# A change to a kernel

A Trainium2 kernel in raw Bass. Each change is traced through the code before it is run; then its result is given, and at the end why.

## The inputs

From the reference program:

~~~python
D_MODEL = 1024
BATCH = 1
SEQ = 256
DEPTH = 2
DEC_BATCH = 8
DEC_SEQ = 1
PAST_LEN = 1024
PAGE_SIZE = 128
N_EVEN = (DEPTH + 1) // 2
N_ODD = DEPTH // 2
MIX_WIDTH = D_MODEL
CONV_CH = MIX_WIDTH // 2
CONV_GROUPS = 8
CONV_W = 3
SGU_CH = MIX_WIDTH // 2
SGU_GROUPS = 4
SGU_GROUP_CH = SGU_CH // SGU_GROUPS
CHUNK = 128
N_HEADS = 16
HEAD_DIM = MIX_WIDTH // N_HEADS
N_KV_HEADS = 4
GROUP = N_HEADS // N_KV_HEADS
ROPE_DIM = HEAD_DIM // 4
ROPE_THETA = 500000.0
IDX_HEADS = 8
IDX_DIM = 64
IDX_ROPE_DIM = IDX_DIM // 4
TOPK_MAX = 256
Q_BLOCK = 64
D_FF = 256 * ((8 * D_MODEL // 3 + 255) // 256)
N_EXPERTS = 8
TOP_K = 2
D_EXPERT = D_MODEL
ALPHA = (2 * DEPTH) ** 0.25
BETA = (8 * DEPTH) ** -0.25
LN_EPS = 1e-5
EVEN_IN = 3 * CONV_CH + 2 * SGU_CH
EVEN_SPLITS = [CONV_CH, 2 * CONV_CH, 3 * CONV_CH, 3 * CONV_CH + SGU_CH]
Q_END = N_HEADS * HEAD_DIM
K_END = Q_END + N_KV_HEADS * HEAD_DIM
V_END = K_END + N_KV_HEADS * HEAD_DIM
QI_END = V_END + IDX_HEADS * IDX_DIM
~~~

The reference program's inputs, by name, type and shape:

~~~text
x_prompt: float32 [1, 256, 1024]
x_sample: float32 [8, 1, 1024]
cache_k: float32 [1, 80, 128, 4, 64]
cache_v: float32 [1, 80, 128, 4, 64]
cache_kidx: float32 [1, 80, 128, 64]
state_conv: float32 [1, 8, 2, 512]
page_table: int32 [8, 8]
ln1_g: float32 [2, 1024]
ln1_b: float32 [2, 1024]
ln2_g: float32 [2, 1024]
ln2_b: float32 [2, 1024]
w_in_even: float32 [1, 1024, 2560]
conv_w: float32 [1, 3, 512]
sgu_ln_g: float32 [1, 512]
sgu_ln_b: float32 [1, 512]
sgu_w: float32 [1, 4, 128, 128]
sgu_b: float32 [1, 4, 128]
w_out_even: float32 [1, 1024, 1024]
ffn_w1: float32 [1, 1024, 2816]
ffn_w3: float32 [1, 1024, 2816]
ffn_w2: float32 [1, 2816, 1024]
w_in_odd: float32 [1, 1024, 2120]
w_out_odd: float32 [1, 1024, 1024]
router_w: float32 [1, 1024, 8]
router_b: float32 [1, 8]
moe_w1: float32 [1, 8, 1024, 1024]
moe_w3: float32 [1, 8, 1024, 1024]
moe_w2: float32 [1, 8, 1024, 1024]
~~~

## The kernel

This version passes the check below. Parts that the changes do not touch are left out, as marked.

~~~python
from contextlib import ExitStack
import numpy as np
import concourse.bass as bass
from concourse import mybir
F32 = mybir.dt.float32
I32 = mybir.dt.int32
U32 = mybir.dt.uint32
ALU = mybir.AluOpType
ACT = mybir.ActivationFunctionType
AX = mybir.AxisListType.X
P = 128
D = 1024
KD = D // P
TP, TS = 256, 8
T = TP + TS
CH = 512
# ... lines 17 to 22 stand in the diff
RUN = 8
TOPK_P, TOPK_S = 64, 256
ALPHA = 4.0 ** 0.25
# ... lines 26 to 28 left out
NSLOT = 6
NB = 4
V_LN1G, V_LN1B, V_LN2G, V_LN2B, V_SG, V_SB, V_CW, NVEC = 0, 16, 32, 48, 64, 68, 72, 84
QI, KI, KK, VV, QQ = 0, 4, 5, 7, 9
ROPED = [QI, QI + 1, QI + 2, QI + 3, KI, KK, KK + 1] + [QQ + c for c in range(KD)]
class Count:
    def __init__(self, sem):
        self.sem, self.base, self.k, self.phase = sem, 0, 0, 0
    def inc(self, ins, by=1):
        ins.then_inc(self.sem, by)
        self.k += by
        return self.base + self.k
    def enter(self, i, per):
        self.start, self.per = self.base + self.k, per
        self.base, self.k, self.phase = self.start + i * per, 0, self.start
    def leave(self, n):
        assert self.k == self.per, (self.k, self.per)
        self.base, self.k = 0, self.start + n * self.per
        self.phase = 0
# ... lines 48 to 54 stand in the diff
        ctx.enter_context(nc.allow_non_contiguous_dma(reason="small tables and packed vectors"))
        def sb(name, shape, dt=F32):
            return ctx.enter_context(nc.sbuf_tensor(name, shape, dt))
        def sem(name):
            return ctx.enter_context(nc.semaphore(name))
        slot = [sb(f"slot{i}", [P, 4096]) for i in range(NSLOT)]
        xT = sb("xT", [P, KD, T])
        rT = sb("rT", [P, KD, T])
        sqT = sb("sqT", [P, KD, T])
# ... lines 64 to 72 stand in the diff
        one8 = sb("one8", [8, P])
        vecraw = sb("vecraw", [NVEC, P])
        vec = sb("vec", [P, NVEC])
# ... lines 76 to 78 left out
        silu = sb("silu", [P, 2, T])
        eps = sb("eps", [P, 1])
# ... lines 81 to 87 left out
        kvs = sb("kvs", [8, 512])
        kit = sb("kit", [P, 3, 64])
        wit = sb("wit", [P, 2, 8])
# ... lines 91 to 104 stand in the diff
        zext = scr[:, 0:4 * 258].rearrange("p (c t) -> p c t", c=4)
        vtok = scr[:, 1040:2064].rearrange("p (t c) -> p t c", t=2)
        wsT = scr[:, 3072:3584].rearrange("p (g i) -> p g i", g=4)
# ... lines 108 to 119 left out
        S = [scr[:, 2048 + 1024 * i:3072 + 1024 * i].rearrange("p (u h s) -> p u h s", u=2, h=2) for i in range(2)]
# ... lines 121 to 130 left out
        lgS = scr[:, 0:1152]
        SS = scr[:, 3072:3072 + 1032]
        bSS = scr[:, 4112:4112 + 1032]
# ... lines 134 to 142 stand in the diff
        slab_in = [sem(f"slab_in{s}") for s in range(NSLOT)]
        pool_consts, causal_w = sem("pool_consts"), sem("causal_w")
        group_done = sem("group_done")
# ... lines 146 to 152 stand in the diff
        z_done, z_t, z_copied = sem("z_done"), sem("z_t"), sem("z_copied")
        rot_done, roped = sem("rot_done"), sem("roped")
        tok_t, tok_copied = sem("tok_t"), sem("tok_copied")
        dots_done, rel_done, rel_used = sem("dots_done"), sem("rel_done"), sem("rel_used")
        sc_causal, bias_done, bias_causal = sem("sc_causal"), sem("bias_done"), sem("bias_causal")
        lg_done, lg_read, exp_done, prob_done = sem("lg_done"), sem("lg_read"), sem("exp_done"), sem("prob_done")
# ... lines 159 to 163 left out
        wib_in, wib_done, sdots, srel_done = sem("wib_in"), sem("wib_done"), sem("sdots"), sem("srel_done")
        score_done, new_masked, row_t, row_done = sem("score_done"), sem("new_masked"), sem("row_t"), sem("row_done")
        row_masked, mask_wide, mask_copied = sem("row_masked"), sem("mask_wide"), sem("mask_copied")
        k_in = [sem(f"k_in{i}") for i in range(2)]
        v_in = [sem(f"v_in{i}") for i in range(2)]
        qbd_done, k_t, k_copied = sem("qbd_done"), sem("k_t"), sem("k_copied")
# ... lines 170 to 182 stand in the diff
        EIN_ORDER = (4, 1, 2, 3, 0)
        G_EIN = KD
        G_MIX = G_EIN + 20
        G_EOUT = G_MIX + 4
        G_UP = G_EOUT + KD
# ... lines 188 to 196 stand in the diff
            return v[:, 0], v[:, 1]
        @block.sync
        def _(sp):
            last = [None] * NSLOT
# ... lines 201 to 218 left out
            before = [last[s] for s in S_UP]
# ... lines 220 to 232 left out
            before = [last[s] for s in S_DOWN]
# ... lines 234 to 262 left out
            def load_expert(s, e):
                if s < 4:
                    for v, w in zip(up_views(s), (moe_w1[0], moe_w3[0])):
                        src = w[bass.ds(e, 1), :, 256 * s:256 * s + 256]
                        load(s, v, src.rearrange("e (k p) n -> p (e k) n", p=P))
                else:
                    src = moe_w2[0][bass.ds(e, 1), :, 512 * (s - 4):512 * (s - 4) + 512]
                    load(s, slab(s, KD, 512), src.rearrange("e (k p) n -> p (e k) n", p=P))
# ... lines 271 to 279 left out
            sp.dma_start(kv(k_p), ktv[:, :, 0:256]).then_inc(kv_stored, 16)
            sp.dma_start(kv(v_p), ktv[:, :, 256:512]).then_inc(kv_stored, 16)
            sp.dma_start(ki_p[0, 0].rearrange("(t p) d -> p t d", p=P), kit[:, 0:2, :]).then_inc(kv_stored, 16)
            sp.dma_start(k_s[0, :, 0].rearrange("b h d -> b (h d)"), kvs[:, 0:256]).then_inc(kv_stored, 16)
            sp.dma_start(v_s[0, :, 0].rearrange("b h d -> b (h d)"), kvs[:, 256:512]).then_inc(kv_stored, 16)
            sp.dma_start(ki_s[0, :, 0], kit[0:8, 2, :]).then_inc(kv_stored, 16)
# ... lines 286 to 300 stand in the diff
        def _(pool):
            pool.memset(ones[:], 1.0 / D).then_inc(pool_consts, 1)
# ... lines 303 to 309 stand in the diff
                             (vecraw[16:32], ln1_b.rearrange("l (c p) -> (l c) p", p=P)),
                             (vecraw[32:48], ln2_g.rearrange("l (c p) -> (l c) p", p=P)),
                             (vecraw[48:64], ln2_b.rearrange("l (c p) -> (l c) p", p=P)),
# ... lines 313 to 332 left out
            pool.affine_select(out=wsr, in_=wsr, pattern=[[0, 4], [-1, P]], compare_op=ALU.is_ge, fill=0.0,
                               base=0, channel_multiplier=1).then_inc(causal_w, 1)
            pool.dma_start(conv_s[0, :, 0, :], str_[1:16:2, :]).then_inc(state_stored, 16)
            pool.wait_ge(idx_done, 1)
            kirows = cache_kidx[0].rearrange("n (r s) d -> (n r) (s d)", s=RUN)
            krows = cache_k[0].rearrange("n (r s) h d -> (n r) (s h d)", s=4)
# ... lines 339 to 348 stand in the diff
                pool.indirect_dma_start(out=dst, out_offset=None, in_=vrows,
                                        in_offset=off(0, b)).then_inc(v_in[b % 2], 16)
            for b in range(2):
                gather_ki(b)
            pool.wait_ge(x_ready, 4 + 2 * KD)
# ... lines 354 to 369 left out
            pool.affine_select(out=sc9, in_=sc9, pattern=[[-1, 8]], compare_op=ALU.is_equal, fill=NEG,
                               base=0, channel_multiplier=1).then_inc(new_masked, 1)
            for u in range(2, 2 * TS):
                pool.wait_ge(k_t, 2 * (u - 1))
                gather_k(u)
# ... lines 375 to 380 stand in the diff
            loads = [Count(s) for s in slab_in]
            got = [0]
            def arrived(s, by=16):
                loads[s].k += by
                pe.wait_ge(slab_in[s], loads[s].base + loads[s].k)
            def bank():
                g = done.base + done.k
                if done.phase + done.k >= NB:
                    pe.wait_ge(group_free, g - (NB - 1))
                return ps[(done.phase + done.k) % NB]
            def group(lhs, rhs, n, m=P):
                out = bank()[0:m, 0:T]
                for k in range(n):
                    mm = pe.matmul(out, lhs(k), rhs(k), start=(k == 0), stop=(k == n - 1))
                done.inc(mm)
            def stats(c, n, src, sq, ready):
                if c == 0 and got[0]:
                    pe.wait_ge(var_done, got[0])
                pe.wait_ge(*ready)
                squares[0] += 1
                pe.wait_ge(sq_done, squares[0])
                pe.matmul(ps[4][:, 0:T], ones[:], src[:, c, :], start=(c == 0), stop=(c == n - 1))
                mm = pe.matmul(ps[5][:, 0:T], ones[:], sq[:, c, :], start=(c == 0), stop=(c == n - 1))
                if c == n - 1:
                    mm.then_inc(stats_done, 1)
                    got[0] += 1
            squares = [0]
# ... lines 408 to 420 left out
            for c in range(KD):
                b = bank()
                for t in range(2):
                    pe.transpose(b[:, P * t:P * t + P], xtok[:, t, P * c:P * c + P], ident)
# ... lines 425 to 431 stand in the diff
            mm.then_inc(even_t, 1)
            for g in range(4):
                mm = pe.transpose(ps[7][:, P * g:P * g + P], wsr[:, g, :], ident)
            mm.then_inc(even_t, 1)
            pe.wait_ge(group_free, KD)
# ... lines 437 to 466 left out
            def up(s, xin):
                arrived(s, 32)
                for j in range(2):
                    for v in up_views(s):
                        group(lambda k: v[:, k, P * j:P * j + P], xin, KD)
# ... lines 472 to 533 left out
            for u in range(4):
                t, c0 = u // 2, 2 * (u % 2)
                L = P * (t + 1)
# ... lines 537 to 544 left out
            def logits(u):
                t, c0 = u // 4, 2 * (u % 4)
                L = P * (t + 1)
# ... lines 548 to 672 left out
            pe.wait_ge(x_ready, 4 + 3 * KD)
            for t in range(3):
                m = P if t < 2 else 8
                out = ps[6][0:m, 8 * t:8 * t + 8]
                for k in range(KD):
# ... lines 678 to 719 stand in the diff
            def squares(n, src, ready):
                for c in range(n):
                    act.wait_ge(ready[0], ready[1] + c + 1)
                    act.activation(sqT[:, c, :], src[:, c, :], ACT.Square).then_inc(sq_done, 1)
            def norm(n, dst, src, g, b):
                norms[0] += 1
                act.wait_ge(var_done, norms[0])
                act.activation(rstd[:], var[:], ACT.Sqrt, bias=eps[:, 0:1]).then_inc(std_done, 1)
                for c in range(n):
                    cen[0] += 1
                    act.wait_ge(centred, cen[0])
                    act.activation(dst[:, c, :], src[:, c, :], ACT.Identity, scale=vec[:, g + c:g + c + 1],
                                   bias=vec[:, b + c:b + c + 1]).then_inc(x_ready, 1)
            def silus(n, g0, first):
                for m in range(n):
                    act.wait_ge(group_done, g0 + 2 * m + 1)
                    act.wait_ge(group_free, g0 + 2 * m - 2)
                    act.activation(silu[:, m % 2, :], ps[(first + 2 * m) % NB][:, 0:T], ACT.Silu).then_inc(silu_done, 1)
# ... lines 738 to 744 stand in the diff
            with act.Fori(0, 2) as i:
                silus(10, G_UP + 20 * i, G_UP % NB)
# ... lines 747 to 752 stand in the diff
            for u in range(4):
                L = P * (u // 2 + 1)
# ... lines 755 to 761 left out
            def exps(u):
                L = P * (u // 4 + 1)
                for half in range(2):
                    act.wait_ge(lg_read, 2 * u + half + 1)
                    for c in range(2):
                        col = 4 * (u % 2) + 2 * half + c
                        row_ = S[u % 2][:, half, c, 0:L]
                        ins = act.activation(row_, row_, ACT.Exp, bias=stat[:, col:col + 1],
# ... lines 770 to 812 left out
            act.activation(SS, SS, ACT.Exp, bias=st8[:, 0:1], accum_out=st8[:, 1:2]).then_inc(sexp_done, 1)
            act.wait_ge(spt_done, 1)
            for a in range(2):
                act.copy(PTs[:, 4 * a:4 * a + 4, :].rearrange("p r q -> p (r q)"), ps[a][:, :]).then_inc(spt_copied, 1)
            act.copy(PTs[0:8, 8, :], ps[6][0:8, 0:P]).then_inc(spt_copied, 1)
            squares(KD, rT, (group_free, G_OOUT))
# ... lines 819 to 830 stand in the diff
            chain = Count(dchain)
            free = Count(group_free)
            norms = [0]
            def mark(ins):
                return chain.inc(ins)
            def link(ins):
                dve.wait_ge(dchain, chain.inc(ins))
            def filled(ahead=0):
                dve.wait_ge(group_done, free.base + free.k + 1 + ahead)
                return ps[(free.phase + free.k + ahead) % NB]
# ... lines 841 to 844 left out
            def norm(n, src):
                norms[0] += 1
                scale = float(KD // n)
                dve.wait_ge(stats_done, norms[0])
                link(V.tensor_scalar(mean[:], ps[4][:, 0:T], scale, None, ALU.mult))
                link(V.tensor_tensor(var[:], mean[:], mean[:], ALU.mult))
                V.scalar_tensor_tensor(out=var[:], in0=ps[5][:, 0:T], scalar=scale, in1=var[:],
                                       op0=ALU.mult, op1=ALU.subtract).then_inc(var_done, 1)
                dve.wait_ge(std_done, norms[0])
                link(V.reciprocal(rstd[:], rstd[:]))
                at = [mark(V.tensor_tensor(src[:, 0, :], src[:, 0, :], mean[:], ALU.subtract))]
                for c in range(n):
                    if c + 1 < n:
# ... lines 858 to 863 stand in the diff
            V.tensor_copy(vec[:], ps[6][:, 0:NVEC])
            V.tensor_copy(stT, ps[6][:, 128:192].rearrange("p (c n) -> p c n", c=4)).then_inc(even_tc, 1)
# ... lines 866 to 901 left out
            for t in range(2):
                ins = V.tensor_copy(vtok[:, t, :], ps[6 + t][:, :])
# ... lines 904 to 920 left out
            def hidden(m, dst):
                filled(1)
                b = ps[(free.phase + free.k + 1) % NB]
                free.inc(V.tensor_tensor(dst, silu[:, m % 2, :], b[:, 0:T], ALU.mult), 2)
            silus = Count(silu_done)
# ... lines 926 to 934 left out
            for m in range(2):
                silus.k += 1
                dve.wait_ge(silu_done, silus.base + silus.k)
# ... lines 938 to 943 stand in the diff
                n = ROPED[q]
                dve.wait_ge(rot_done, q + 1)
                mark(V.tensor_tensor(mean[:], hT[:, n, :], rope[:, 0, :], ALU.mult))
                link(V.tensor_tensor(var[:], ps[4 + q % 2][:, 0:T], rope[:, 1, :], ALU.mult))
                V.tensor_tensor(hT[:, n, :], mean[:], var[:], ALU.add).then_inc(roped, 1)
# ... lines 949 to 973 left out
            for u in range(4):
                t, c0 = u // 2, 2 * (u % 2)
                L = P * (t + 1)
                for half in range(2):
                    v = 2 * u + half
                    dve.wait_ge(rel_done, v + 1)
                    for c in range(2):
                        wgt = wit[:, t, 2 * (c0 + c) + half:2 * (c0 + c) + half + 1]
                        src = rel[half][:, c, 0:L]
                        if u % 2 == 0 and half == 0 and c == 0:
                            ins = V.tensor_scalar(sc[:, t, 0:L], src, wgt, None, ALU.mult)
                        else:
                            ins = V.scalar_tensor_tensor(out=sc[:, t, 0:L], in0=src, scalar=wgt, in1=sc[:, t, 0:L],
# ... lines 987 to 996 left out
            for t in range(2):
                L = P * (t + 1)
# ... lines 999 to 1002 left out
            def masked_logits(u):
                t = u // 4
                L = P * (t + 1)
# ... lines 1006 to 1018 left out
            def probs(u):
                L = P * (u // 4 + 1)
# ... lines 1021 to 1062 left out
            for a in range(2):
# ... lines 1064 to 1068 left out
                ins = V.tensor_reduce(out=score[:, a].rearrange("p r b -> p b r"),
# ... lines 1070 to 1094 left out
            dve.wait_ge(v_used, TS)
            for j in range(2):
                o = ps[4][:, 64 * j:64 * j + 64].rearrange("p (b x) -> p x b", b=8)
                V.tensor_copy(yT[lo, 4 * j:4 * j + 4, TP:T], o[lo, 0:4])
                ins = V.tensor_copy(yT[hi, 4 * j:4 * j + 4, TP:T], o[hi, 4:8])
# ... lines 1100 to 1163 stand in the diff
    rope = np.zeros((2, P, T), np.float32)
    rope[0] = 1.0
# ... lines 1166 to 1179 left out
def kernel(**inputs):
    import concourse.bacc as bacc
    from concourse.bass_utils import run_bass_kernel_spmd
    nc = bacc.Bacc("TRN2", target_bir_lowering=False, num_devices=1)
    arrays = {name: np.ascontiguousarray(inputs[name]) for name in INPUTS}
# ... lines 1185 to 1190 stand in the diff
    return tuple(got.results[0][f"out_{i}"] for i in range(len(OUTPUTS)))
~~~

## The check

Each version is built for the chip and then run in the instruction-level simulator with its race detector on. The run must end, and the outputs must be finite and agree with the reference within bounds. A version can fail by a data race, a semaphore race, a deadlock, NaN or inf, wrong values, a read of memory that it has not written, or a refusal by the build. The simulator fills memory that was never written with NaN and refuses most reads of bytes that still belong to an earlier tile.

## Change 1, to the kernel above

~~~diff
--- before.py
+++ after.py
@@ -17,6 +17,8 @@
 FF = 2816
 KF = FF // P
 NE = 8
+CAP = 112
+ROUNDS = -(-(TP + TS) // CAP)
 PAST, PAGE = 1024, 128
 NPOOL = 80
 NPG = PAST // PAGE
@@ -48,7 +50,7 @@
 def build(nc, x_prompt, x_sample, cache_k, cache_v, cache_kidx, state_conv, page_table,
           ln1_g, ln1_b, ln2_g, ln2_b, w_in_even, conv_w, sgu_ln_g, sgu_ln_b, sgu_w, sgu_b,
           w_out_even, ffn_w1, ffn_w3, ffn_w2, w_in_odd, w_out_odd, router_w, router_b,
-          moe_w1, moe_w3, moe_w2, c_square, c_rope, c_pick,
+          moe_w1, moe_w3, moe_w2, c_square, c_rope, c_pick, x_rows, r_rows,
           y_p, y_s, k_p, v_p, ki_p, conv_p, k_s, v_s, ki_s, conv_s, chunk_s):
     ctx = ExitStack()
     with ctx:
@@ -64,9 +66,10 @@
         hT = sb("hT", [P, KF, T])
         yT = sb("yT", [P, KD, T])
         scr = sb("scr", [P, 6144])
-        kbuf = [sb("kbuf", [P, 4 * 256]), hT[:, 17:21, :].rearrange("p c t -> p (c t)")[:, 0:1024]]
-        kibuf = [sb(f"kibuf{i}", [P, RUN * 64]) for i in range(2)]
-        square = sb("square", [P, 3, P])
+        cache = sb("cache", [P, 2048])
+        kbuf = [cache[:, 0:1024], hT[:, 17:21, :].rearrange("p c t -> p (c t)")[:, 0:1024]]
+        kibuf = [cache[:, 1024 + 512 * i:1536 + 512 * i] for i in range(2)]
+        square = sb("square", [P, 5, P])
         rope = sb("rope", [P, 2, T])
         pick = sb("pick", [8, P])
         ones = sb("ones", [P, P])
@@ -91,14 +94,32 @@
         wiT = sb("wiT", [8, T])
         stat = sb("stat", [P, 24])
         qiB = sb("qiB", [P, 8, 8])
-        rt = sb("rt", [P, 3, 48])
+        lgr = sb("lgr", [P, 3, 8])
+        top = sb("top", [P, 3, 8])
+        mxi = sb("mxi", [P, 3, 8], U32)
+        topi = sb("topi", [P, 3, 8])
+        gate = sb("gate", [P, 4, 3])
+        choice = sb("choice", [P, 3, 3, 8])
+        place = sb("place", [P, 3, 8])
+        tg = sb("tg", [P, 3, 8, 2])
+        rowk = sb("rowk", [P, 3, 2], I32)
+        tmp8 = sb("tmp8", [P, 3, 8])
+        tmp8b = sb("tmp8b", [P, 3, 8])
+        rowf = sb("rowf", [P, 2, 3])
+        cnt = sb("cnt", [P, 4])
+        npass = sb("npass", [1, 1], I32)
         iota8 = sb("iota8", [P, 8])
-        mxi = sb("mxi", [P, 8], U32)
+        iotac = sb("iotac", [P, ROUNDS * CAP])
+        tokg = sb("tokg", [P, ROUNDS * NE + 1, 2])
+        curi = sb("curi", [P, 1], I32)
+        curg = sb("curg", [P, 2])
+        fin = sb("fin", [P, 3, 16])
         mx8p = sb("mx8p", [P, 8])
-        one_cell = sb("one_cell", [1, 2])
         ident = square[:, 0, :]
         rot = square[:, 1, :]
         swap = square[:, 2, :]
+        before = square[:, 3, :]
+        all1 = square[:, 4, :]
         ps = [ctx.enter_context(nc.psum_tensor(f"ps{i}", [P, 512], F32)) for i in range(8)]
         xtok = scr[:, 0:2048].rearrange("p (t d) -> p t d", t=2)
         xstok = scr[0:8, 2048:3072]
@@ -134,9 +155,15 @@
         PTs = scr[:, 0:1152].rearrange("p (r q) -> p r q", r=9)
         st8 = scr[:, 5152:5168]
         mx8 = scr[0:8, 5168:5176]
-        combT = wiT
-        yacc = hT[:, KD:2 * KD, :]
-        ytile = hT[:, 0:12, 0:256]
+        flat = lambda a: a[:].rearrange("p c t -> p (c t)")
+        xrow = flat(hT)[:, 0:3072].rearrange("p (t d) -> p t d", t=3)
+        hg = flat(hT)[:, 3072:3072 + KD * CAP].rearrange("p (c s) -> p c s", c=KD)
+        xgT = flat(hT)[:, 4000:4000 + KD * CAP].rearrange("p (c s) -> p c s", c=KD)
+        xg = flat(rT)[0:CAP, 0:D]
+        orow = flat(yT)[0:CAP, 0:D]
+        sel = scr[:, 0:3 * NE * CAP].rearrange("p (t e s) -> p t e s", t=3, e=NE)
+        res = scr[:, :].rearrange("p (t k d) -> p t k d", t=3, k=2)
+        silug = silu[:].rearrange("p a t -> p (a t)")[:, 0:2 * CAP].rearrange("p (a s) -> p a s", a=2)
         def slab(s, k, n):
             return slot[s][:, 0:k * n].rearrange("p (k n) -> p k n", k=k)
         consts_in, x_in, even_in, idx_in = sem("consts_in"), sem("x_in"), sem("even_in"), sem("idx_in")
@@ -146,7 +173,7 @@
         group_free = sem("group_free")
         silu_done = sem("silu_done")
         even_t, even_tc = sem("even_t"), sem("even_tc")
-        resid_done, sq_done = sem("resid_done"), sem("sq_done")
+        sq_done = sem("sq_done")
         stats_done, var_done, std_done = sem("stats_done"), sem("var_done"), sem("std_done")
         centred, x_ready = sem("centred"), sem("x_ready")
         vt_done, vt_copied = sem("vt_done"), sem("vt_copied")
@@ -170,13 +197,17 @@
         slg_done, slg_copied, slg_t = sem("slg_done"), sem("slg_copied"), sem("slg_t")
         smax_done, sexp_done, sprob_done = sem("smax_done"), sem("sexp_done"), sem("sprob_done")
         spt_done, spt_copied, v_used, so_done = sem("spt_done"), sem("spt_copied"), sem("v_used"), sem("so_done")
-        route_in, route_done, gate_e, comb_done, comb_t, combT_done, comb_wide, comb_ready = (
-            sem("route_in"), sem("route_done"), sem("gate_e"), sem("comb_done"), sem("comb_t"),
-            sem("combT_done"), sem("comb_wide"), sem("comb_ready"))
-        yt_done, yt_copied = sem("yt_done"), sem("yt_copied")
+        route_in, route_done, gate_e = sem("route_in"), sem("route_done"), sem("gate_e")
+        xt_t, xt_copied, rows_stored = sem("xt_t"), sem("xt_copied"), sem("rows_stored")
+        chosen, counted, passes_ready = sem("chosen"), sem("counted"), sem("passes_ready")
+        sel_ready, sel_done, cur_ready = sem("sel_ready"), sem("sel_done"), sem("cur_ready")
+        xg_in, rowk_ready, gb_in = sem("xg_in"), sem("rowk_ready"), sem("gb_in")
+        res_in = [sem(f"res_in{t}") for t in range(3)]
+        zeros_ready, rows_cleared = sem("zeros_ready"), sem("rows_cleared")
+        fvar, fstd, final_ready = sem("fvar"), sem("fstd"), sem("final_ready")
         even_stored, state_stored, kv_stored, y_stored = (
             sem("even_stored"), sem("state_stored"), sem("kv_stored"), sem("y_stored"))
-        dchain = sem("dchain")
+        dchain, tchain = sem("dchain"), sem("tchain")
         block = ctx.enter_context(nc.Block())
         S_EIN, S_EOUT, S_UP, S_UPLAST = (0, 1, 2, 3, 4), (5, 0), (1, 2, 3, 4, 5), 0
         S_DOWN, S_OIN, S_OOUT = (1, 2, 3, 4), (5, 0, 1, 2, 3), (4, 5)
@@ -188,9 +219,9 @@
         G_DOWN = G_UP + 2 * KF
         G_OIN = G_DOWN + KD
         G_OOUT = G_OIN + 18
-        G_COMB = G_OOUT + KD
-        G_MOE = G_COMB + NE
-        G_EXP = 3 * KD
+        G_XG = G_OOUT + KD
+        G_MOE = G_XG + 2
+        G_EXP = KD + 2 + 2
         kdim = "(k p) n -> p k n"
         def up_views(s):
             v = slot[s][:, :].rearrange("p (w k n) -> p w k n", w=2, k=KD)
@@ -286,15 +317,18 @@
             for s in (4, 5):
                 slot_free(s, None)
                 load_expert(s, 0)
-            with sp.Fori(1, NE) as e:
+            sp.wait_ge(passes_ready, 1)
+            n = sp.value_load(npass[0:1, 0:1], min_val=NE, max_val=ROUNDS * NE)
+            with sp.Fori(1, n) as i:
                 for s in range(NSLOT):
-                    sp.wait_ge(group_done, G_MOE + (e - 1) * G_EXP + 4 * (s + 1))
-                    load_expert(s, e)
+                    sp.wait_ge(group_done, G_MOE + (i - 1) * G_EXP + (2 * (s + 1) if s < 4 else KD + 2 + s - 3))
+                    load_expert(s, i % NE)
             for t in range(3):
-                sp.wait_ge(yt_copied, 2 * (t + 1))
-                m = P if t < 2 else 8
-                dst = y_p[0, P * t:P * t + P, :] if t < 2 else y_s[:, 0, :]
-                sp.dma_start(dst.rearrange("p (c q) -> p c q", q=256), ytile[0:m, 4 * t:4 * t + 4, :]).then_inc(y_stored, 16)
+                sp.wait_ge(final_ready, t + 1)
+                if t < 2:
+                    sp.dma_start(y_p[0, P * t:P * t + P, :], res[:, t, 0, :]).then_inc(y_stored, 16)
+                else:
+                    sp.dma_start(y_s[:, 0, :], res[0:8, t, 0, :]).then_inc(y_stored, 16)
             for stored, n in ((even_stored, 3), (state_stored, 1), (kv_stored, 6), (y_stored, 3)):
                 sp.wait_ge(stored, 16 * n)
         @block.gpsimd
@@ -303,7 +337,11 @@
             pool.memset(one8[:], 1.0).then_inc(pool_consts, 1)
             pool.iota(iota8[:], pattern=[[1, 8]], base=0, channel_multiplier=0,
                       allow_small_or_imprecise_dtypes=True).then_inc(pool_consts, 1)
-            pool.memset(one_cell[:], 0.0).then_inc(pool_consts, 1)
+            pool.iota(iotac[:], pattern=[[1, ROUNDS * CAP]], base=1, channel_multiplier=0,
+                      allow_small_or_imprecise_dtypes=True).then_inc(pool_consts, 1)
+            for t in range(3):
+                pool.iota(tg[:, t, :, 0], pattern=[[0, 8]], base=P * t, channel_multiplier=1,
+                          allow_small_or_imprecise_dtypes=True).then_inc(pool_consts, 1)
             pool.memset(eps[:], EPS).then_inc(pool_consts, 1)
             n = 0
             for dst, src in ((vecraw[0:16], ln1_g.rearrange("l (c p) -> (l c) p", p=P)),
@@ -339,10 +377,10 @@
             vrows = cache_v[0].rearrange("n (r s) h d -> (n r) (s h d)", s=RUN)
             off = lambda a, b: bass.IndirectOffsetOnAxis(ap=idx[:, a, b:b + 1].bitcast(U32), axis=0)
             def gather_ki(b):
-                pool.indirect_dma_start(out=kibuf[b % 2][:], out_offset=None, in_=kirows,
+                pool.indirect_dma_start(out=kibuf[b % 2], out_offset=None, in_=kirows,
                                         in_offset=off(0, b)).then_inc(ki_in[b % 2], 16)
             def gather_k(u):
-                pool.indirect_dma_start(out=kbuf[u % 2][:], out_offset=None, in_=krows,
+                pool.indirect_dma_start(out=kbuf[u % 2], out_offset=None, in_=krows,
                                         in_offset=off(1 + u % 2, u // 2)).then_inc(k_in[u % 2], 16)
             def gather_v(b):
                 dst = (rT, sqT)[b % 2][:].rearrange("p c t -> p (c t)")[:, 0:RUN * 256]
@@ -375,6 +413,37 @@
             for b in range(2, TS):
                 pool.wait_ge(v_used, b - 1)
                 gather_v(b)
+            for a, v in enumerate((ln2_g, ln2_b)):
+                pool.dma_start(cache[:, D * a:D * a + D], v[1:2, :].to_broadcast([P, D])).then_inc(gb_in, 16)
+            pool.wait_ge(xt_copied, 6)
+            pool.dma_start(x_rows[0:TP, :].rearrange("(t p) d -> p t d", p=P), xrow[:, 0:2, :]).then_inc(rows_stored, 16)
+            pool.dma_start(x_rows[TP:T, :], xrow[0:8, 2, :]).then_inc(rows_stored, 16)
+            def gather_x(now, places):
+                if places:
+                    pool.wait_ge(sel_done, places)
+                pool.wait_ge(cur_ready, now)
+                pool.indirect_dma_start(out=xg, out_offset=None, in_=x_rows,
+                                        in_offset=bass.IndirectOffsetOnAxis(ap=curi[0:CAP, 0:1].bitcast(U32), axis=0)
+                                        ).then_inc(xg_in, 16)
+            pool.wait_ge(rows_cleared, 16)
+            gather_x(1, 0)
+            pool.wait_ge(passes_ready, 1)
+            n = pool.value_load(npass[0:1, 0:1], min_val=NE, max_val=ROUNDS * NE)
+            stored = pool.snap(32 + 16 * n)
+            with pool.Fori(0, n) as i:
+                pool.wait_ge(group_done, G_MOE + (i - 1) * G_EXP + KD + 2)
+                following = pool.snap(i + 2)
+                gather_x(following, ROUNDS)
+                pool.wait_ge(group_free, G_MOE + (i + 1) * G_EXP)
+                pool.dma_start(r_rows[bass.ds(i * CAP, CAP), :], orow).then_inc(rows_stored, 16)
+            pool.wait_ge(rowk_ready, 1)
+            pool.wait_ge(rows_stored, stored)
+            for t in range(3):
+                m = P if t < 2 else 8
+                for k in range(2):
+                    pool.indirect_dma_start(out=res[0:m, t, k, :], out_offset=None, in_=r_rows,
+                                            in_offset=bass.IndirectOffsetOnAxis(
+                                                ap=rowk[0:m, t, k:k + 1].bitcast(U32), axis=0)).then_inc(res_in[t], 16)
         @block.tensor
         def _(pe):
             done = Count(group_done)
@@ -425,7 +494,7 @@
                 done.inc(pe.transpose(b[:, TP:T], xstok[:, P * c:P * c + P], square[0:8, 0, 0:8]))
             pe.wait_ge(even_in, 16 * 12)
             pe.wait_ge(causal_w, 1)
-            pe.wait_ge(pool_consts, 5)
+            pe.wait_ge(pool_consts, 8)
             pe.transpose(ps[6][:, 0:NVEC], vecraw[:], square[0:NVEC, 0, 0:NVEC])
             for c in range(4):
                 mm = pe.transpose(ps[6][:, 128 + 16 * c:144 + 16 * c], str_[:, P * c:P * c + P], square[0:16, 0, 0:16])
@@ -678,42 +747,74 @@
                     pe.matmul(out, xT[:, k, P * t:P * t + m], wrt[:, k, :], start=(k == 0), stop=False)
                 mm = pe.matmul(out, one8[0:1, 0:m], wrb[:], start=False, stop=True)
                 mm.then_inc(route_done, 1)
-            pe.wait_ge(comb_done, 3)
-            for t in range(3):
-                m = P if t < 2 else 8
-                mm = pe.transpose(ps[7][0:8, P * t:P * t + m], rt[0:m, t, 40:48], square[0:m, 0, 0:m])
-            mm.then_inc(comb_t, 1)
-            pe.wait_ge(combT_done, 1)
-            for e in range(NE):
-                b = bank()
-                done.inc(pe.matmul(b[:, 0:T], square[0:8, 0, e:e + 1].to_broadcast([8, P]), combT[:],
-                                   start=True, stop=True))
-            with pe.Fori(0, NE) as e:
-                done.enter(e, G_EXP)
-                for s in range(NSLOT):
-                    loads[s].enter(e, 32 if s < 4 else 16)
-                    if s < 4:
-                        up(s, x)
-                    else:
-                        if s == 4:
-                            pe.wait_ge(group_free, G_MOE + e * G_EXP + 2 * KD)
-                        arrived(s)
-                        for j in range(4):
-                            group(lambda k: slab(s, KD, 512)[:, k, P * j:P * j + P], lambda k: hT[:, k, :], KD)
-                    loads[s].leave(NE)
-                done.leave(NE)
-            for c in range(KD):
-                stats(c, KD, rT, sqT, (resid_done, c + 1))
-            pe.wait_ge(x_ready, 4 + 4 * KD)
             for t in range(3):
                 m = P if t < 2 else 8
                 for a in range(2):
-                    n = 2 * t + a
-                    if n >= 2:
-                        pe.wait_ge(yt_copied, n - 1)
+                    q = 2 * t + a
+                    if q >= 2:
+                        pe.wait_ge(xt_copied, q - 1)
+                    else:
+                        pe.wait_ge(var_done, got[0])
                     for c in range(4):
-                        mm = pe.transpose(ps[6 + n % 2][0:m, P * c:P * c + P], xT[:, 4 * a + c, P * t:P * t + m], ident)
-                    mm.then_inc(yt_done, 1)
+                        mm = pe.transpose(ps[4 + q % 2][0:m, P * c:P * c + P], xT[:, 4 * a + c, P * t:P * t + m], ident)
+                    mm.then_inc(xt_t, 1)
+            pe.wait_ge(chosen, 1)
+            for t in range(4):
+                m = 8 if t == 2 else P
+                out = ps[7][0:m, 8 * t:8 * t + 8]
+                last = min(t, 2)
+                for k in range(last + 1):
+                    mk = P if k < 2 else 8
+                    w = before if k == t else all1
+                    mm = pe.matmul(out, w[0:mk, 0:m], choice[0:mk, 2, k, :], start=(k == 0), stop=(k == last))
+            mm.then_inc(counted, 1)
+            for r in range(ROUNDS):
+                for e in range(NE):
+                    out = ps[(6, 7, 6)[r]][0:CAP, 2 * e:2 * e + 2]
+                    for t in range(3):
+                        m = P if t < 2 else 8
+                        if e == 0:
+                            pe.wait_ge(sel_ready, 3 * r + t + 1)
+                        mm = pe.matmul(out, sel[0:m, t, e, :], tg[0:m, t, e, :], start=(t == 0), stop=(t == 2))
+                mm.then_inc(sel_done, 1)
+            def gathered():
+                for a in range(2):
+                    b = bank()
+                    for c in range(4):
+                        mm = pe.transpose(b[:, CAP * c:CAP * c + CAP], xg[:, P * (4 * a + c):P * (4 * a + c) + P],
+                                          square[0:CAP, 0, 0:CAP])
+                    done.inc(mm)
+            pe.wait_ge(xg_in, 16)
+            gathered()
+            pe.wait_ge(passes_ready, 1)
+            n = pe.value_load(npass[0:1, 0:1], min_val=NE, max_val=ROUNDS * NE)
+            with pe.Fori(0, n) as i:
+                done.enter(i, G_EXP)
+                for s in range(NSLOT):
+                    loads[s].enter(i, 32 if s < 4 else 16)
+                pe.wait_ge(group_free, done.base)
+                for s in range(4):
+                    arrived(s, 32)
+                    for j in range(2):
+                        b = bank()
+                        for a, v in enumerate(up_views(s)):
+                            for k in range(KD):
+                                mm = pe.matmul(b[:, CAP * a:CAP * a + CAP], v[:, k, P * j:P * j + P], xgT[:, k, :],
+                                               start=(k == 0), stop=(k == KD - 1))
+                        done.inc(mm)
+                pe.wait_ge(xg_in, 16 * (i + 2))
+                gathered()
+                pe.wait_ge(group_free, done.base + KD)
+                for s in (4, 5):
+                    arrived(s)
+                    b = bank()
+                    for k in range(KD):
+                        mm = pe.matmul(b[0:CAP, :], hg[:, k, :], slab(s, KD, 512)[:, k, :],
+                                       start=(k == 0), stop=(k == KD - 1))
+                    done.inc(mm)
+                for s in range(NSLOT):
+                    loads[s].leave(n)
+                done.leave(n)
         @block.scalar
         def _(act):
             norms, cen = [0], [0]
@@ -738,7 +839,7 @@
             vT = hT[:, 16:20, :]
             squares(4, vT, (group_free, G_EIN))
             act.wait_ge(even_tc, 2)
-            act.wait_ge(pool_consts, 5)
+            act.wait_ge(pool_consts, 8)
             norm(4, vT, vT, V_SG, V_SB)
             squares(KD, rT, (group_free, G_EOUT))
             norm(KD, xT, rT, V_LN1G, V_LN1B)
@@ -747,6 +848,11 @@
             silus(2, G_UP + 40, G_UP % NB)
             squares(KD, rT, (group_free, G_DOWN))
             norm(KD, xT, rT, V_LN2G, V_LN2B)
+            act.wait_ge(zeros_ready, 1)
+            act.dma_start(r_rows[NE * CAP:ROUNDS * NE * CAP, :].rearrange("(p a) (c q) -> p (a c) q", p=P, q=512),
+                          silu[:].rearrange("p a t -> p (a t)")[:, 0:512].unsqueeze(1)
+                          .to_broadcast([P, (ROUNDS - 1) * NE * CAP * 2 // P, 512])
+                          ).then_inc(rows_cleared, 16)
             act.wait_ge(tok_t, 1)
             act.copy(ktv[:, 0, :], ps[4][:, :]).then_inc(tok_copied, 1)
             act.copy(kvs[:], ps[6][0:8, :]).then_inc(tok_copied, 1)
@@ -819,12 +925,23 @@
             norm(KD, xT, rT, V_LN1G + 8, V_LN1B + 8)
             for t in range(3):
                 m = P if t < 2 else 8
-                act.wait_ge(route_in, t + 1)
-                act.activation(rt[0:m, t, 25:26], rt[0:m, t, 24:25], ACT.Exp).then_inc(gate_e, 1)
-            with act.Fori(0, NE) as e:
-                silus(KD, G_MOE + e * G_EXP, G_MOE % NB)
-            squares(KD, rT, (resid_done, 0))
-            norm(KD, xT, rT, V_LN2G + 8, V_LN2B + 8)
+                for a in range(2):
+                    q = 2 * t + a
+                    act.wait_ge(xt_t, q + 1)
+                    act.copy(xrow[0:m, t, 512 * a:512 * a + 512], ps[4 + q % 2][0:m, :]).then_inc(xt_copied, 1)
+                    if q == 1:
+                        act.wait_ge(route_in, 1)
+                        act.activation(gate[:, 1, :], gate[:, 0, :], ACT.Exp).then_inc(gate_e, 1)
+            act.wait_ge(passes_ready, 1)
+            act.wait_ge(rows_cleared, 16)
+            n = act.value_load(npass[0:1, 0:1], min_val=NE, max_val=ROUNDS * NE)
+            with act.Fori(0, n) as i:
+                for m in range(KD):
+                    act.wait_ge(group_done, G_MOE + i * G_EXP + m + 1)
+                    act.wait_ge(group_free, G_MOE + i * G_EXP + m - 1)
+                    act.activation(silug[:, m % 2, :], ps[(G_MOE + m) % NB][:, 0:CAP], ACT.Silu).then_inc(silu_done, 1)
+            act.wait_ge(fvar, 1)
+            act.activation(fin[:, :, 14], fin[:, :, 13], ACT.Sqrt, bias=eps[:, 0:1]).then_inc(fstd, 1)
         @block.vector
         def _(dve):
             V = nc.vector
@@ -858,6 +975,10 @@
                         at.append(mark(V.tensor_tensor(src[:, c + 1, :], src[:, c + 1, :], mean[:], ALU.subtract)))
                     dve.wait_ge(dchain, at[c])
                     V.tensor_tensor(src[:, c, :], src[:, c, :], rstd[:], ALU.mult).then_inc(centred, 1)
+            V.memset(lgr[:], 0.0)
+            V.memset(place[:], 0.0)
+            V.memset(fin[:], 1.0)
+            V.memset(tokg[:, ROUNDS * NE, :], 0.0)
             for c in range(KD):
                 free.inc(V.tensor_copy(xT[:, c, :], filled()[:, 0:T]))
             dve.wait_ge(even_t, 1)
@@ -938,6 +1059,7 @@
                 hidden(m, hT[:, 20 + m, :])
             residual(KD)
             norm(KD, rT)
+            V.memset(silu[:], 0.0).then_inc(zeros_ready, 1)
             ropes = [0]
             def turn():
                 q = ropes[0]
@@ -1100,64 +1222,133 @@
             ins.then_inc(so_done, 1)
             residual(KD)
             norm(KD, rT)
+            dve.wait_ge(route_done, 3)
+            V.tensor_copy(lgr[:, 0:2, :], ps[6][:, 0:16].rearrange("p (t e) -> p t e", t=2))
+            link(V.tensor_copy(lgr[0:8, 2, :], ps[6][0:8, 16:24]))
             for t in range(3):
-                m = P if t < 2 else 8
-                r = rt[0:m, t, :]
-                dve.wait_ge(route_done, 3)
-                link(V.tensor_copy(r[:, 0:8], ps[6][0:m, 8 * t:8 * t + 8]))
-                link(V.max(out=r[:, 8:16], in_=r[:, 0:8]))
-                V.tensor_tensor(r[:, 24:25], r[:, 9:10], r[:, 8:9], ALU.subtract).then_inc(route_in, 1)
-                link(V.max_index(mxi[0:m, :], r[:, 8:16], r[:, 0:8]))
-                link(V.tensor_copy(r[:, 16:24], mxi[0:m, :]))
-                dve.wait_ge(gate_e, t + 1)
-                link(V.tensor_scalar(r[:, 26:27], r[:, 25:26], 1.0, None, ALU.add))
-                link(V.reciprocal(r[:, 27:28], r[:, 26:27]))
-                link(V.tensor_tensor(r[:, 28:29], r[:, 27:28], r[:, 25:26], ALU.mult))
-                mark(V.tensor_scalar(r[:, 32:40], iota8[0:m, :], r[:, 16:17], r[:, 27:28], ALU.is_equal, ALU.mult))
-                link(V.tensor_scalar(r[:, 40:48], iota8[0:m, :], r[:, 17:18], r[:, 28:29], ALU.is_equal, ALU.mult))
-                V.tensor_tensor(r[:, 40:48], r[:, 40:48], r[:, 32:40], ALU.add).then_inc(comb_done, 1)
-            dve.wait_ge(comb_t, 1)
-            V.tensor_copy(combT[:], ps[7][0:8, 0:T]).then_inc(combT_done, 1)
-            for e in range(NE):
-                free.inc(V.tensor_copy(yT[:, e, :], filled()[:, 0:T]))
-            link(V.memset(yacc, 0.0))
+                mark(V.max(out=top[:, t, :], in_=lgr[:, t, :]))
+            dve.wait_ge(dchain, chain.k)
+            V.tensor_tensor(gate[:, 0, :], top[:, :, 1], top[:, :, 0], ALU.subtract).then_inc(route_in, 1)
+            for t in range(3):
+                mark(V.max_index(mxi[:, t, :], top[:, t, :], lgr[:, t, :]))
+            dve.wait_ge(dchain, chain.k)
+            link(V.tensor_copy(topi[:], mxi[:]))
+            wide = lambda a: a.unsqueeze(2).to_broadcast([P, 3, 8])
+            io = iota8[:].unsqueeze(1).to_broadcast([P, 3, 8])
+            for k in range(2):
+                mark(V.tensor_tensor(choice[:, k], io, wide(topi[:, :, k]), ALU.is_equal))
+            dve.wait_ge(dchain, chain.k)
+            V.tensor_tensor(choice[:, 2], choice[:, 0], choice[:, 1], ALU.add).then_inc(chosen, 1)
+            dve.wait_ge(gate_e, 1)
+            link(V.tensor_scalar(gate[:, 2, :], gate[:, 1, :], 1.0, None, ALU.add))
+            link(V.reciprocal(gate[:, 2, :], gate[:, 2, :]))
+            link(V.tensor_tensor(gate[:, 3, :], gate[:, 2, :], gate[:, 1, :], ALU.mult))
+            mark(V.tensor_tensor(tmp8[:], choice[:, 0], wide(gate[:, 2, :]), ALU.mult))
+            link(V.tensor_tensor(tmp8b[:], choice[:, 1], wide(gate[:, 3, :]), ALU.mult))
+            mark(V.tensor_tensor(tg[:, :, :, 1], tmp8[:], tmp8b[:], ALU.add))
+            dve.wait_ge(counted, 1)
+            mark(V.scalar_tensor_tensor(out=place[:, 0:2, :], in0=ps[7][:, 0:16].rearrange("p (t e) -> p t e", t=2),
+                                        scalar=1.0, in1=choice[:, 2, 0:2, :], op0=ALU.add, op1=ALU.mult))
+            mark(V.scalar_tensor_tensor(out=place[0:8, 2, :], in0=ps[7][0:8, 16:24],
+                                        scalar=1.0, in1=choice[0:8, 2, 2, :], op0=ALU.add, op1=ALU.mult))
+            link(V.reduce_max(cnt[:, 0:1], ps[7][:, 24:32], AX))
+            def sel_round(r):
+                if r:
+                    dve.wait_ge(sel_done, r)
+                for t in range(3):
+                    m = P if t < 2 else 8
+                    V.tensor_tensor(sel[0:m, t], iotac[0:m, CAP * r:CAP * r + CAP].unsqueeze(1).to_broadcast([m, NE, CAP]),
+                                    place[0:m, t, :].unsqueeze(2).to_broadcast([m, NE, CAP]),
+                                    ALU.is_equal).then_inc(sel_ready, 1)
+            def places(r):
+                dve.wait_ge(sel_done, r + 1)
+                link(V.tensor_copy(tokg[0:CAP, NE * r:NE * r + NE, :],
+                                   ps[(6, 7, 6)[r]][0:CAP, 0:2 * NE].rearrange("p (e a) -> p e a", a=2)))
+            def current(i):
+                V.tensor_copy(curi[0:CAP, :], tokg[0:CAP, bass.ds(i, 1), 0]).then_inc(cur_ready, 1)
+            sel_round(0)
+            mark(V.tensor_scalar(cnt[:, 1:2], cnt[:, 0:1], float(CAP), float(NE), ALU.is_gt, ALU.mult))
+            link(V.tensor_scalar(cnt[:, 2:3], cnt[:, 0:1], 2.0 * CAP, float(NE), ALU.is_gt, ALU.mult))
+            link(V.scalar_tensor_tensor(out=cnt[:, 3:4], in0=cnt[:, 1:2], scalar=float(NE), in1=cnt[:, 2:3],
+                                        op0=ALU.add, op1=ALU.add))
+            V.tensor_copy(npass[:], cnt[0:1, 3:4]).then_inc(passes_ready, 1)
+            places(0)
+            current(0)
+            sel_round(1)
+            places(1)
+            sel_round(2)
+            places(2)
+            over = float(NE * CAP - CAP)
+            mark(V.tensor_scalar(tmp8[:], place[:], CAP + 1.0, over, ALU.is_ge, ALU.mult))
+            link(V.tensor_scalar(tmp8b[:], place[:], 2.0 * CAP + 1.0, over, ALU.is_ge, ALU.mult))
+            link(V.tensor_tensor(tmp8[:], tmp8[:], tmp8b[:], ALU.add))
+            link(V.scalar_tensor_tensor(out=tmp8[:], in0=place[:], scalar=-1.0, in1=tmp8[:], op0=ALU.add, op1=ALU.add))
+            link(V.scalar_tensor_tensor(out=tmp8[:], in0=io, scalar=float(CAP), in1=tmp8[:], op0=ALU.mult, op1=ALU.add))
+            for k in range(2):
+                link(V.tensor_tensor(tmp8b[:], tmp8[:], choice[:, k], ALU.mult))
+                link(V.tensor_reduce(out=rowf[:, k, :], in_=tmp8b[:], axis=AX, op=ALU.add))
+                ins = V.tensor_copy(rowk[:, :, k], rowf[:, k, :])
+            ins.then_inc(rowk_ready, 1)
+            def gathered():
+                for a in range(2):
+                    free.inc(V.tensor_copy(xgT[:, 4 * a:4 * a + 4, :],
+                                           filled()[:, 0:4 * CAP].rearrange("p (c s) -> p c s", c=4)))
+            gathered()
             dve.wait_ge(group_free, free.k)
-            with dve.Fori(0, NE) as e:
-                free.enter(e, G_EXP)
-                silus.enter(e, KD)
-                chain.enter(e, KD + 1)
+            n = dve.value_load(npass[0:1, 0:1], min_val=NE, max_val=ROUNDS * NE)
+            with dve.Fori(0, n) as i:
+                free.enter(i, G_EXP)
+                silus.enter(i, KD)
+                chain.enter(i, 1)
+                link(V.tensor_copy(curg[0:CAP, :], tokg[0:CAP, bass.ds(i, 1), :].rearrange("p a b -> p (a b)")))
+                current(i + 1)
                 for m in range(KD):
                     silus.k += 1
                     dve.wait_ge(silu_done, silus.base + silus.k)
-                    s_ = silu[:, m % 2, :]
-                    link(V.tensor_tensor(s_, s_, yT[:, bass.ds(e, 1), :].rearrange("p a t -> p (a t)"), ALU.mult))
-                    hidden(m, hT[:, m, :])
-                for c in range(KD):
-                    free.inc(V.tensor_tensor(yacc[:, c, :], yacc[:, c, :], filled()[:, 0:T], ALU.add))
+                    free.inc(V.tensor_tensor(hg[:, m, :], silug[:, m % 2, :],
+                                             filled()[:, CAP:2 * CAP], ALU.mult))
+                gathered()
+                dve.wait_ge(rows_stored, 32 + 16 * i)
+                for a in range(2):
+                    b = filled()
+                    free.inc(V.tensor_scalar(orow[:, 512 * a:512 * a + 512], b[0:CAP, :], curg[0:CAP, 1:2], None,
+                                             ALU.mult))
                 dve.wait_ge(group_free, free.base + free.k)
-                link(V.memset(one_cell[:], 0.0))
-                chain.leave(NE)
-                silus.leave(NE)
-                free.leave(NE)
-            for c in range(KD):
-                V.scalar_tensor_tensor(out=rT[:, c, :], in0=xT[:, c, :], scalar=ALPHA, in1=yacc[:, c, :],
-                                       op0=ALU.mult, op1=ALU.add).then_inc(resid_done, 1)
-            norm(KD, rT)
+                chain.leave(n)
+                silus.leave(n)
+                free.leave(n)
+            tail = Count(tchain)
+            then = lambda ins: dve.wait_ge(tchain, tail.inc(ins))
+            dve.wait_ge(gb_in, 32)
             for t in range(3):
                 m = P if t < 2 else 8
-                for a in range(2):
-                    n = 2 * t + a
-                    dve.wait_ge(yt_done, n + 1)
-                    V.tensor_copy(ytile[0:m, 4 * t + 2 * a:4 * t + 2 * a + 2, :],
-                                  ps[6 + n % 2][0:m, :].rearrange("p (c q) -> p c q", c=2)).then_inc(yt_copied, 1)
+                a, b = res[0:m, t, 0, :], res[0:m, t, 1, :]
+                dve.wait_ge(res_in[t], 32)
+                then(V.scalar_tensor_tensor(out=a, in0=xrow[0:m, t, :], scalar=ALPHA, in1=a, op0=ALU.mult, op1=ALU.add))
+                then(V.tensor_tensor(a, a, b, ALU.add))
+                for h in range(2):
+                    ins = V.bn_stats(fin[0:m, t, 6 * h:6 * h + 6], a[:, 512 * h:512 * h + 512])
+                then(ins)
+                ins = V.bn_aggr(fin[0:m, t, 12:14], fin[0:m, t, 0:12])
+            ins.then_inc(fvar, 1)
+            dve.wait_ge(fstd, 1)
+            then(V.reciprocal(fin[:, :, 15], fin[:, :, 14]))
+            for t in range(3):
+                m = P if t < 2 else 8
+                a = res[0:m, t, 0, :]
+                then(V.tensor_scalar(a, a, fin[0:m, t, 12:13], fin[0:m, t, 15:16], ALU.subtract, ALU.mult))
+                then(V.tensor_tensor(a, a, cache[0:m, 0:D], ALU.mult))
+                V.tensor_tensor(a, a, cache[0:m, D:2 * D], ALU.add).then_inc(final_ready, 1)
 def constants():
-    square = np.zeros((3, P, P), np.float32)
+    square = np.zeros((5, P, P), np.float32)
     square[0] = np.eye(P)
     for h in (0, 64):
         for i in range(8):
             square[1, h + i + 8, h + i] = -1.0
             square[1, h + i, h + i + 8] = 1.0
     square[2] = np.roll(np.eye(P), 64, axis=0)
+    square[3] = np.triu(np.ones((P, P)), 1)
+    square[4] = 1.0
     inv = np.float32(500000.0) ** (-np.arange(8, dtype=np.float32) / np.float32(8))
     pos = np.concatenate([np.arange(TP), np.full(TS, PAST)]).astype(np.float32)
     ang = (pos[:, None] * inv[None, :].astype(np.float32)).astype(np.float32)
@@ -1185,6 +1376,9 @@
     arrays.update(constants())
     args = [nc.dram_tensor(name, a.shape, mybir.dt.from_np(a.dtype), kind="ExternalInput").ap()
             for name, a in arrays.items()]
+    scratch = [nc.dram_tensor(name, shape, F32, kind="Internal").ap()
+               for name, shape in (("x_rows", (T, D)), ("r_rows", (ROUNDS * NE * CAP, D)))]
+    args += scratch
     args += [nc.dram_tensor(f"out_{i}", shape, F32, kind="ExternalOutput").ap() for i, shape in enumerate(OUTPUTS)]
     build(nc, *args)
     got = run_bass_kernel_spmd(nc, [arrays], core_ids=[0])
~~~

### Trace

1. Hunks in order.
- CAP = 112 and ROUNDS = ceil(264/112) = 3. Two DRAM tensors, `x_rows` (264 x 1024) and `r_rows` (2688 x 1024), become arguments.
- `cache` [P, 2048] carries `kbuf[0]` and both `kibuf` halves; `square` grows to 5 matrices. Routing tables replace `rt`; `one_cell` goes.
- New views: `xrow`, `hg`, `xgT` in hT; `xg` in rT; `orow` in yT; `sel` and `res` in scr; `silug` in silu.
- Semaphores for the dense combine go, and routing, gather and store ones come. G_XG adds 2 groups; G_EXP = 12.
- SP: loop over n passes, then stores from `res`. Pool: iotas, gamma/beta loads, row stores, gathers. PE: row transposes, counts, sel rounds, pass loop. ACT: clearing DMA, row copies, silus. DVE: routing, pass loop, final norm. Host constants gain `before` and `all1`.

2. Do the views fit? hT holds 22*264 = 5808 elements per partition. `xrow` takes 0:3072, `hg` 3072:3968, `xgT` 4000:4896, all disjoint. `sel` needs 3*8*112 = 2688 of 6144, and `res` takes exactly 6144. `xg` and `orow` take 1024 of 2112. `silug` takes 224 of 528.

3. pool_consts: ones, one8, iota8, iotac, three tg iotas and eps give 8, and PE and ACT wait for 8. The counts agree.

4. Clearing DMA: rows 896 to 2688 are 1792 rows, 14 per partition, two halves each, giving 28 blocks of 512. The broadcast count is 2*8*112*2//128 = 28. Its source is memset before `zeros_ready`, and ACT waits for `rows_cleared` 16 before writing `silug`. Pool waits for it too, so no pass store meets the zero fill.

5. Are `cache` bytes still being read when gamma and beta land? The Pool loop before them last waits `v_used` 6. The V products need the probabilities, which need all K transposes, so the old readers of kbuf should be past; the exact PE lines are left out.

6. Routing. `choice[:, 2]` feeds counts: t=0 uses `before`; t=1 uses all1, before; t=2 uses all1, all1, before on 8 rows; t=3 uses all1 three times and gives totals. `triu(...,1)` counts earlier tokens, and place = (count + 1) * choice starts at 1, matching iotac with base 1. lgr is zeroed, so rows 8..127 of t=2 are defined.

7. PSUM banks 6 and 7. Round 0 writes bank 6 after `sel_ready`, later than DVE's lgr reads. Round 1 writes bank 7 after DVE's linked count reads. Round 2 writes bank 6 only after `sel_ready` 7, which follows `places(0)`. `sel_round(1)` waits `sel_done` 1 before overwriting `sel`. The reuse is ordered.

8. Pass loop counts. Per pass PE completes 8 + 2 + 2 = 12 groups and DVE frees the same. ACT at m waits group_free base + m - 1, so buffer m-2 is consumed. SP slot waits are 2, 4, 6, 8 for slots 0-3 and 11, 12 for 4, 5. They match PE's order.

9. Can the in-loop gather overwrite `xg` too soon? At i=0 Pool waits `G_MOE + (i - 1) * G_EXP + KD + 2` = G_MOE - 2, which is before the first transposes. However `gather_x(2, ROUNDS)` also waits `cur_ready` 2. DVE raises that only in iteration 0, after its `gathered()` has waited group_done G_MOE. In a middle trip i=3, `cur_ready` 5 follows all of pass 2. The last trip, i=n-1, is like it, and reads tokg column n, which exists (25 columns). The weak count is covered by the second wait.

10. `curi` WAR: `current(i+1)` follows DVE's consumption of the preceding gather's transposes, and PE made those after `xg_in`. Old gathers have finished reading the indices.

11. `orow`: DVE waits `rows_stored` 32 + 16*i, so store i-1 has landed; Pool stores only after group_free G_MOE + 12(i+1). Values possible at that point are exactly the awaited ones.

12. What about reads of `x_rows`? Pool writes it with two DMAs:
`pool.dma_start(x_rows[0:TP, :]...).then_inc(rows_stored, 16)` and `pool.dma_start(x_rows[TP:T, :], ...).then_inc(rows_stored, 16)`.
Next come `pool.wait_ge(rows_cleared, 16)` and `gather_x(1, 0)`. With places 0 that call waits only `cur_ready` 1, then gathers with `in_=x_rows`. `rows_cleared` counts ACT's DMA to r_rows, issued much earlier. `cur_ready` 1 comes from DVE after round 0 of selection; its history holds `xt_t`-free routing work and no `rows_stored`. DVE's first `rows_stored` wait, for 32, is inside the pass loop, later than the gather's own result. Pool's wait for `stored` is after its loop. Nothing holds the first gather for the row stores.

13. Does sharing the Pool queue order them? In "DMA: Bandwidth & Descriptors" the Trainium skill states that a DMA reading what an earlier DMA wrote may see stale data even on one engine and queue, and that the issuing engine must wait on the first one's full completion count. Here 32 is never awaited before the gather. So the DRAM write and read of `x_rows` are unordered on every schedule.

14. Later gathers: for the gather in iteration 0, `cur_ready` 2 follows `xg_in` 16, the full count of the first gather, which Pool issued after both stores; from iteration 1 the DVE wait of iteration 0 also stands before it. So the first gather is the exposed one.

15. Remaining places. The `r_rows` gathers wait `rows_stored` at 32 + 16n, all stores. `res_in[t]` waits 32 for two gathers. `res` overwrites `sel` after `rowk_ready`, which follows `sel_done` 3. `fvar`, `fstd` and the `tchain` waits order the final norm; y_stored is 3 DMAs. No build refusal is visible in operands: DMA touches only SBUF and DRAM, and PSUM is read by DVE and ACT only.

16. Weighing: the rest of the protocol closes, while the first gather of `x_rows` lacks any wait for the two stores that fill it. On a chip slow stores could also give unwritten or stale rows; in the check the race detector should report the unordered DRAM pair. The forecast is a data race on `x_rows`.

Verdict before the run: it fails with a data race (chance of passing: 8 in 100).

### Result

The version failed with a data race.

~~~text
RaceCondition: Single-core race (core 0)
READ(x_rows) without proper synchronization with prior op WRITE(x_rows) that updates rows_stored to 16, but this READ only waited on rows_stored >= 0. Both are SDMA packets (numbered per (queue, engine) ring, over the whole run, in the order their producers registered them): prior is packets on SWDGE queue 0 (qPoolDynamic) engines 0,1,2,3,4,5,6,7,8,9,10,11,12,13,14,15 (#60 on engine 0); current is packet #62 on SWDGE queue 0 (qPoolDynamic) engine 0: one is a single packet on engine 0 and the other is sprayed over several engines, of which that one is not known to move, alone, the bytes both to [cut]
Prior Instruction I-493 :  PL DMACopy wait:S[xt_copied]>=6 out=[dt.float32@x_rows_set:[[1024, 128], [131072, 2], [1, 1024]]] in=[dt.float32@hT_set:[[5808, 128], [1024, 2], [1, 1024]]] queue=qPoolDynamic mode=Copy oob_is_err=True cce_op=AluOpType.bypass single_packet=False ant_dge_precooked=False  update:S[rows_stored]+=16
Current Instruction I-499 :  PL DMACopy out=[dt.float32@rT_set:[[2112, 112], [1, 1024]]] in=[dt.float32@x_rows_set:[[1024, 264], [1, 1024]], dt.uint32@curi_set:[[1, 112], [1, 1]], R[Pool_last_index_497]] queue=qPoolDynamic mode=Copy oob_is_err=True cce_op=AluOpType.bypass single_packet=False ant_dge_precooked=False  update:S[xg_in]+=16
~~~

## Trying a fix

Step 12 found this fault. I-493 is the first store into `x_rows`, raising `rows_stored` to 16; I-499 is `gather_x(1, 0)`, which waited for `rows_stored` at 0. Both stores must land, so Pool needs 32 before the first gather; program order then covers the gathers of step 14. The message is cut.

~~~diff
--- before.py
+++ after.py
@@ -427,4 +427,5 @@
                                         ).then_inc(xg_in, 16)
             pool.wait_ge(rows_cleared, 16)
+            pool.wait_ge(rows_stored, 32)
             gather_x(1, 0)
             pool.wait_ge(passes_ready, 1)
~~~

The two stores give exactly 32, so the new wait holds every gather from `x_rows` until both have landed. It cannot deadlock: both DMAs are issued before it and need nothing later. Every pass store that raises `rows_stored` again comes after the wait in Pool's program. The later counts of 32 + 16*i and 32 + 16*n are unchanged. The remaining risk is a second fault in the pass loop or the final norm that this race hid. Chance of passing: 82 in 100.

The patched version passed the check.

The run confirms that the wait for 32 removes the reported race and that no other fault stops this check; the patched version was not run on a chip. It cures the fault with the order needed and keeps the whole change. No other printed place needs the wait: all later `x_rows` gathers follow it in Pool's program.

## Why change 1 failed

The rule comes from the Trainium skill's page "DMA: Bandwidth & Descriptors": only the full completion count shows that a DMA's data has landed. Before the change there was no `x_rows`: the experts took their input from `xT` in SBUF, behind engine semaphores.

By that rule a chip could gather stale rows too (not run).

The trace in hindsight. The forecast was right, by the right cause. Steps 12 and 13 decided it.

One side remark in step 12 is false: "its history holds `xt_t`-free routing work". DVE waits `gate_e` 1, which ACT raises only after `act.wait_ge(xt_t, q + 1)` with q = 1, so `xt_t` 2 lies in that history. The absence of `rows_stored` still holds.

The message names only one pair, and the patched version's wait stands before every gather from `x_rows`. Step 5 rested on left-out PE lines. The recounted numbers agree: 28 blocks, 8 constants, 12 groups, slot waits up to 12. The pass of the patched version supports the closures in steps 7 to 11.

To carry over. When a change stages rows in DRAM and gathers them back, look before the first gather for a wait on the stores' own semaphore at its full count (here 32): such a wait orders the gather after the stores. The wait may stand on another engine, ahead of something that the gather waits for, as DVE's wait in iteration 0 does for the gathers from iteration 1 on. A wait on another tensor's DMA that was issued before the stores (here `rows_cleared`), with no such wait behind it, or a shared Pool queue, does not stand in for it.
